# A change to a kernel

A Trainium2 kernel in raw Bass. Each change is traced through the code before it is run; then its result is given, and at the end why.

## The inputs

From the reference program:

~~~python
D_MODEL = 1024
BATCH = 1
SEQ = 256
DEPTH = 1
N_META = 16
GDN_HEADS = 8
GDN_DK = 128
GDN_DV = 128
CONV_WIDTH = 4
CHUNK = 64
ATT_HEADS = 8
ATT_KV_HEADS = 2
ATT_HD = 128
ATT_GROUP = ATT_HEADS // ATT_KV_HEADS
IDX_HEADS = 8
IDX_HD = 64
TOPK_MAX = 256
Q_BLOCK = 128
ROPE_THETA = 10000.0
D_FF = 4 * D_MODEL
EPS = 1e-6
GDN_QK_W = GDN_HEADS * GDN_DK
GDN_V_W = GDN_HEADS * GDN_DV
ATT_Q_W = ATT_HEADS * ATT_HD
ATT_KV_W = ATT_KV_HEADS * ATT_HD
SPLITS = (GDN_QK_W, GDN_QK_W, GDN_V_W, GDN_V_W, GDN_HEADS, GDN_HEADS,
          ATT_Q_W, ATT_KV_W, ATT_KV_W, IDX_HEADS * IDX_HD, IDX_HD, IDX_HEADS,
          D_MODEL, D_MODEL)
N_IN = sum(SPLITS)
DEPTH_2 = 2
N_A_LAYERS = DEPTH_2 // 2
N_B_LAYERS = DEPTH_2 - N_A_LAYERS
RET_HEADS = 4
RET_QK_DIM = D_MODEL // RET_HEADS
RET_V_DIM = 2 * RET_QK_DIM
RET_CHUNK = 128
DIFF_HEAD_DIM = 64
DIFF_HEADS = D_MODEL // (2 * DIFF_HEAD_DIM)
D_FF_2 = ((8 * D_MODEL // 3 + 127) // 128) * 128
CONV_WIDTH_2 = 3
ROPE_BASE = 10000.0
def setup_inputs(seed=0):
    out = dict(first_inputs(seed))
    for name, value in second_inputs(seed + 1).items():
        if name != "x":
            out[name + "_2"] = value
    return out
def setup_inputs(seed=0):
    import zlib
    import numpy as np
    out = dict(_drawn_inputs(seed))
    spreads = {}
    factors = {'post_mlp_norm': 2.693,
     'a_norm_post_2': 4.49,
     'kv_norm_2': 5.011,
     'b_norm_pre_2': 7.735,
     'b_norm_post_2': 63.671,
     'b_subln_2': 58.531,
     'ffn_norm_pre_2': 2.99,
     'ffn_norm_post_2': 4.402,
     'ffn_conv_b_2': 3.004}
    for name, (base, spread) in spreads.items():
        noise = np.random.default_rng([zlib.crc32(name.encode()), seed]).standard_normal(out[name].shape)
        drawn = base * np.exp(spread * noise) if base else spread * noise
        out[name] = __import__('jax').numpy.asarray(drawn.astype(out[name].dtype))
    for name, factor in factors.items():
        out[name] = (out[name] * factor).astype(out[name].dtype)
    return out
~~~

## The kernel

This version passes the check below. Parts that the changes do not touch are left out, as marked.

~~~python
import math
from contextlib import ExitStack
import numpy as np
import concourse.bass as bass
from concourse import mybir
F32 = mybir.dt.float32
F32R = mybir.dt.float32r
ALU = mybir.AluOpType
ACT = mybir.ActivationFunctionType
AX = mybir.AxisListType
P = 128
D = 1024
KT = D // P
NCOL = 256
META = 16
SEQ = 256
# ... lines 17 to 24 left out
FT2 = FF2 // P
# ... lines 26 to 28 left out
STREAM = [("small", 1), ("qkv", 12), ("iq", 2), ("av", 1), ("ak", 1), ("aq", 4), ("gb", 4), ("z", 4),
# ... lines 30 to 32 left out
FIRST = {}
_at = 0
for _name, _count in STREAM:
    FIRST[_name] = _at
# ... lines 37 to 84 left out
        self.eng, self.sem, self.n = eng, sem, 0
    def link(self, ins):
        ins.then_inc(self.sem, 1)
        self.n = self.n + 1
        self.eng.wait_ge(self.sem, self.n)
def slots(eng, name, step, body=4, chain=None, links=0, lead=0):
    first, count = FIRST[name], dict(STREAM)[name]
# ... lines 92 to 95 left out
        before = chain.n if chain else 0
# ... lines 97 to 105 left out
def program(nc, stream, params, const1, const2, x_in, x_tok, gains, y_out):
    ctx = ExitStack()
    with ctx:
        base = -(-nc.sbuf_base // 64) * 64
        arena = ctx.enter_context(nc.sbuf_tensor("arena", [P, (nc.sbuf_usable_end - base) // 4 - 32], F32))
        del arena
        def at(name, off, shape, dt=F32):
            return nc.alloc_sbuf_tensor_at(name, shape, dt, offset=base + off)
        RAW_N = 4
        raw = at("raw", 0, [P, RAW_N, KT, NCOL])
        wlo = at("wlo", 0, [P, RAW_N, KT, NCOL], F32R)
        whi = at("whi", 32768, [P, RAW_N, KT, NCOL], F32R)
# ... lines 118 to 125 left out
        eps = nxt("eps", [P, 3])
# ... lines 127 to 142 left out
        ss = nxt("ss", [P, 4])
        bs = nxt("bs", [P, 2])
        rc = nxt("rc", [P, 2])
# ... lines 146 to 155 left out
        HB = PC + 4 * NC1
        h = at("h", HB, [P, KT, T1])
        ht = at("ht", HB, [P, 2, D])
        B = HB + 8704
        xhi = at("xhi", B, [P, KT, T1], F32R)
        xlo = at("xlo", B + 8704, [P, KT, T1], F32R)
# ... lines 162 to 181 left out
        junk = at("junk", B + 92672, [P, D])
# ... lines 183 to 224 left out
        uhi = at("uhi", B + 17408, [P, 32, SEQ], F32R)
        ulo = at("ulo", B + 50176, [P, 32, SEQ], F32R)
# ... lines 227 to 231 left out
        ro = at("ro", B + 72704, [P, 4, 2, 512])
        rss = at("rss", B + 109568, [P, 2, 8])
        rjunk = at("rjunk", B + 110080, [P, 2, 512])
        rt1 = at("rt1", B + 99328, [P, 2, SEQ])
        rt2 = at("rt2", B + 101376, [P, 2, SEQ])
# ... lines 237 to 242 stand in the diff
        fy = at("fy", B + 70656, [P, 2, 2, SEQ])
        fs = at("fs", B + 66560, [P, 2, SEQ])
# ... lines 245 to 249 left out
        dv = at("dv", B + 50176, [P, 2, 1024])
# ... lines 251 to 262 left out
        PS = [ctx.enter_context(nc.psum_tensor(f"lin{n}", [P, 2, 512], F32)) for n in range(2)]
        AUX = [ctx.enter_context(nc.psum_tensor(f"aux{n}", [P, 512], F32)) for n in range(4)]
        def sem(name):
            return ctx.enter_context(nc.semaphore(name))
        w_loaded = [sem(f"w_loaded{r}") for r in range(RAW_N)]
        hi_ready = sem("hi_ready")
        lo_ready = sem("lo_ready")
        slot_done = sem("slot_done")
        pair_free = [sem(f"pair_free{n}") for n in range(2)]
# ... lines 272 to 285 left out
        def S(name):
            if name not in named:
                named[name] = sem(name)
            return named[name]
        filled = [0] * 4
        USE = {}
# ... lines 292 to 295 left out
        def fill(name):
            bank, n = USE[name]
# ... lines 298 to 300 left out
        def is_full(ins, name):
            ins.then_inc(aux_full[USE[name][0]], 1)
        def full(eng, name):
            bank, n = USE[name]
            eng.wait_ge(aux_full[bank], n)
            return AUX[bank]
        def is_free(ins, name):
            ins.then_inc(aux_free[USE[name][0]], 1)
        def pcol(name, n=0, count=1):
            return par[:, PCOL[name] + n:PCOL[name] + n + count]
        def pdyn(name, n, count=1):
# ... lines 312 to 316 left out
        ident = cst("ident")
# ... lines 318 to 356 left out
        for bank, name in ((0, "vt0_0"), (1, "kt0_0"), (2, "vt1_0"), (3, "kt1_0"), (0, "vt1_1"), (1, "kt1_1"),
                           (2, "gb0_0"), (3, "gb1_0"), (0, "gb1_1"), (1, "kk0_0"), (2, "kk1_0"), (3, "qk1_0"),
                           (0, "kk1_1"), (1, "qk1_1")):
# ... lines 360 to 371 left out
        for bank, name in ((2, "r1_0"), (0, "gb2_0"), (1, "gb2_1"), (3, "r1_1")):
# ... lines 373 to 375 left out
        for bank, name in ((2, "kk2_0"), (3, "qk2_0"), (0, "v1_0"), (1, "v1_1"), (2, "kk2_1"), (3, "qk2_1"),
                           (0, "vt2_0"), (1, "vt2_1"), (2, "o1_0"), (3, "s1_0"), (2, "o1_1"), (1, "s1_1")):
# ... lines 378 to 388 left out
        for bank, name in ((0, "v2_0"), (1, "v2_1"), (2, "o2_0"), (3, "o2_1")):
# ... lines 390 to 398 left out
        for hh in range(4):
            use(hh, f"rs{hh}")
        for hh in range(4):
# ... lines 402 to 413 left out
        for bank, name in ((1, "dw0"), (2, "dw1"), (3, "dp2"), (0, "dt6"), (1, "dt7"), (2, "dp3"), (3, "dw2"), (0, "dw3")):
            use(bank, name)
        use_turn("ffn1")
        def load_hi(s0, it):
            if s0 >= NSLOT:
                return
            nc.scalar.wait_ge(w_loaded[s0 % 4], 16 * (s0 // 4 + 1) + 16 * it)
            if s0 >= RAW_N:
                nc.scalar.wait_ge(slot_done, s0 - RAW_N + 1 + 4 * it)
            nc.scalar.copy(whi[:, s0 % 4], raw[:, s0 % 4]).then_inc(hi_ready, 1)
        def load_lo(s0, it):
            if s0 >= NSLOT:
                return
# ... lines 427 to 432 stand in the diff
            if u0 >= 2:
                nc.tensor.wait_ge(pair_free[u0 % 2], u0 // 2 + it * per)
        def mm3(out, s0, kt, cols, hi, lo, start, stop, swap=False):
            wh, wl = whi[:, s0 % 4, kt, cols], wlo[:, s0 % 4, kt, cols]
            if swap:
                trio = ((hi, wh), (hi, wl), (lo, wh))
            else:
                trio = ((wh, hi), (wh, lo), (wl, hi))
            for n, (a, b) in enumerate(trio):
                ins = nc.tensor.matmul(out, a, b, start=start and n == 0, stop=stop and n == 2)
            return ins
        def feature_slot(s0, pair, hi, lo, ready=None):
            T = hi.shape[-1]
            step = 2 if ready else KT
            for k1 in range(0, KT, step):
                if ready:
                    nc.tensor.wait_ge(S(ready), k1 // 2 + 1)
                for t in range(2):
                    for kt in range(k1, k1 + step):
# ... lines 452 to 470 stand in the diff
                ins = mm3(out, s0, kt, cols, hi[:, kt, t0:t0 + m], lo[:, kt, t0:t0 + m], kt == 0, kt == KT - 1,
                          swap=True)
            return ins
        POST = {"wout": "postmix", "down": "postmlp", "ro": "postret", "do": "postdiff", "fd0": "postffn0",
                "fd1": "postffn1"}
# ... lines 476 to 481 stand in the diff
        n = 0
        for name, count in STREAM:
# ... lines 484 to 496 stand in the diff
        def quarters(w, s0):
            return w[:, s0 % 4].rearrange("p (k a) n -> p k (a n)", a=2)
        def part_of(name, j):
# ... lines 500 to 514 stand in the diff
                        pair_in(u, 0, 0)
                    if name == "ro":
                        for t in range(2):
                            after(pe, f"rw{g}_{t}")
# ... lines 519 to 529 stand in the diff
                    ins.then_inc(S("tile_" + tag), 1)
                if behind and j == 0 and c:
                    behind()
        def turn_place(pre, kt):
# ... lines 534 to 571 stand in the diff
            for c in range(2):
                ins = nc.tensor.transpose(b[:, c * P:c * P + P], rcol[:, c:c + 1].to_broadcast([P, P]), ident)
            is_full(ins, "rstd_" + name)
# ... lines 575 to 585 left out
        def after(eng, name):
            bank, n = USE[name]
            eng.wait_ge(aux_free[bank], n)
        def pair_done(eng, u):
            eng.wait_ge(pair_free[u % 2], u // 2 + 1)
# ... lines 591 to 594 left out
        def _(sp):
# ... lines 596 to 599 left out
            sp.dma_start(raw[:, 0], stream[0]).then_inc(w_loaded[0], 16)
            sp.dma_start(raw[:, 1], stream[1]).then_inc(w_loaded[1], 16)
# ... lines 602 to 604 left out
            for s in range(2, 4):
                sp.dma_start(raw[:, s], stream[s]).then_inc(w_loaded[s], 16)
            sp.dma_start(c1[:, head:NC1], const1[:, head:NC1]).then_inc(c1_in, 16)
            with sp.Fori(1, NSLOT // 4) as it:
                for r in range(4):
                    sp.wait_ge(slot_done, it * 4 + (r - 3))
                    slot = stream[bass.ds(it * 4 + r, 1)].rearrange("o p k n -> (o p) k n")
                    sp.dma_start(raw[:, r], slot).then_inc(w_loaded[r], 16)
            for s in range(NSLOT // 4 * 4, NSLOT):
                sp.wait_ge(slot_done, s - 3)
                sp.dma_start(raw[:, s % 4], stream[s]).then_inc(w_loaded[s % 4], 16)
            sp.wait_ge(S("h_postffn1"), 4)
            sp.dma_start(y_out[:, 0], ht[:, 0]).then_inc(out_done, 16)
            for n in range(2):
                a = slice(n * 512, n * 512 + 512)
                sp.wait_ge(S("h_postffn1"), 7 + 2 * n)
                sp.dma_start(y_out[:, 1, a], ht[:, 1, a]).then_inc(out_done, 16)
            sp.wait_ge(out_done, 48)
        def pool_low(pool, first, end):
            for s in range(first, end):
                pool.wait_ge(lo_ready, s - 1)
                pool.wait_ge(hi_ready, s)
                nc.gpsimd.tensor_tensor(wlo[:, s % 4], raw[:, s % 4], whi[:, s % 4].bitcast(F32), ALU.subtract)\
                    .then_inc(lo_ready, 1)
# ... lines 629 to 631 left out
        def pool_body(pool, own):
# ... lines 633 to 640 left out
            pool.dma_start(ht[:], x_tok).then_inc(S("ht_in"), 16)
# ... lines 642 to 647 left out
            for k in range(2):
                def tail(s0, it, j):
# ... lines 650 to 657 left out
                    nc.gpsimd.tensor_tensor(flo[:, bass.ds(j + 4 * it, 1)], fu[:, s0 % 2].unsqueeze(1),
                                            fhi[:, bass.ds(j + 4 * it, 1)].bitcast(F32), ALU.subtract).then_inc(S("f_lo"), 1)
                slots(pool, f"fu{k}", tail)
                pool.wait_ge(S(["h_postret", "h_postdiff"][k]), 9)
                pool_gain(pool, f"fd{k}")
# ... lines 663 to 684 stand in the diff
                                                   scale=pcol("b_pre", kt))
                    ins.then_inc(S("x2hi"), 1)
# ... lines 687 to 692 stand in the diff
                a = slice(2 * c, 2 * c + 2)
                nc.scalar.copy(xhi[:, a], xf[:, a]).then_inc(S("xhi_mix"), 1)
        def act_layer_out(act, own, name, pre=None):
            tag, group, count = POST[name], GROUP[name], dict(STREAM)[name]
# ... lines 697 to 727 stand in the diff
            act.wait_ge(set_up, 1)
            nc.scalar.activation(gtmp[:, 2, 0, 1:2], eps[:, 0:1], ACT.Sqrt)
            for c in range(4):
# ... lines 731 to 733 left out
                nc.scalar.activation(sq[:, a], h[:, a], ACT.Square).then_inc(S("sq_mix"), 1)
# ... lines 735 to 739 left out
            act.wait_ge(slot_done, 1)
            nc.scalar.copy(ik[:], PS[0][:, 0, 0:T1])
            nc.scalar.copy(smf[0:24], PS[0][0:24, 1, 0:T1]).then_inc(pair_free[0], 1)
            load_hi(3, 0)
            act.wait_ge(par_in, 16)
            def conv(s0, it, j):
                u0 = pair_first["qkv"] + j
                if j % 4 == 0:
                    nc.scalar.activation(gtmp[:, 2, 0, 1:2], eps[:, 0:1], ACT.Silu)
                act.wait_ge(slot_done, s0 + 1 + 4 * it)
                for t in range(2):
                    col = (2 * j + t) * 4 + 3 + it * 32
                    ins = nc.scalar.activation(ctmp[:, u0 % 2, t], PS[u0 % 2][:, t, 0:T1], ACT.Copy,
                                               scale=pdyn("conv", col))
                ins.then_inc(S("conv_tap"), 1)
                load_hi(s0 + 3, it)
                act.wait_ge(pair_free[u0 % 2], u0 // 2 + 1 + 2 * it)
# ... lines 757 to 761 left out
            for name in ("wbg",):
                for j in range(4):
                    act.wait_ge(S("merged"), j + 1)
                    nc.scalar.copy(xhi[:, 2 * j:2 * j + 2, 0:SEQ], merged[:, 2 * j:2 * j + 2]).then_inc(S("mhi"), 1)
                    load_hi(FIRST[name] + j + 3, 0)
            act_layer_out(act, own, "wout", "mlp")
            def up(s0, it, j):
                u0 = pair_first["up"] + j
# ... lines 770 to 1131 left out
        def act_ffn(act, own, k):
# ... lines 1133 to 1135 left out
            def conv(s0, it, j):
                u0 = pair_first[f"fu{k}"] + j
# ... lines 1138 to 1144 left out
                for t in range(2):
                    ins = nc.scalar.activation(ft[:, p, t], fy[:, p, t], ACT.Identity,
                                               scale=pdyn(f"f_conv{k}", (t * FT2 + j) * 3 + 2 + 12 * it),
                                               bias=pdyn(f"f_bias{k}", t * FT2 + j + 4 * it))
# ... lines 1149 to 1155 left out
            last = FT2 - 1
            high((FIRST[f"fu{k}"] + last) % 2, slice(last, FT2), k * FT2 + last, 0)
            act_layer_out(act, own, f"fd{k}", "diff" if k == 0 else None)
        def dve_mix(dve, own):
            dve.wait_ge(gain_in, 16)
            for kt in range(KT):
                if kt % 4 == 0:
                    dve.wait_ge(x_loaded[kt // 4], 16)
                nc.vector.tensor_scalar(xg[:, kt], h[:, kt], pcol("pre_mix", kt), None, ALU.mult).then_inc(S("xg"), 1)
            after(dve, "norm_mix")
            own.link(nc.vector.reciprocal(rstd[:], rstd[:]))
            def low(c):
                dve.wait_ge(S("xhi_mix"), c + 1)
                a = slice(2 * c, 2 * c + 2)
                nc.vector.tensor_tensor(xlo[:, a], xf[:, a], xhi[:, a].bitcast(F32), ALU.subtract)\
                    .then_inc(S("xlo_mix"), 1)
# ... lines 1172 to 1183 left out
        def dve_layer_out(dve, own, name, pre=None):
            tag, group, count = POST[name], GROUP[name], dict(STREAM)[name]
            def gained(u, c, lo, hi, base):
                return nc.vector.tensor_tensor(yt[:, c, base + lo:base + hi], PS[u % 2][:, c, lo:hi],
                                               gp[:, base + lo:base + hi], ALU.mult)
# ... lines 1189 to 1250 stand in the diff
                    for q in range(2):
                        kt = 2 * b + q
                        ins = nc.vector.scalar_tensor_tensor(x2lo[:, kt], k[:, q * SEQ:q * SEQ + SEQ],
                                                             pcol("b_pre", kt), x2hi[:, kt].bitcast(F32), ALU.mult,
                                                             ALU.subtract)
# ... lines 1256 to 1262 stand in the diff
                load_lo(s0 + 3, it)
            slots(nc.vector, name, step)
        def dve_body(dve, own):
# ... lines 1266 to 1272 left out
            def conv(s0, it, j):
                u0 = pair_first["qkv"] + j
# ... lines 1275 to 1284 left out
                ins.then_inc(pair_free[u0 % 2], 1)
# ... lines 1286 to 1556 left out
            def residual(s, g):
                b = full(dve, f"r{s}_{g}")
                after(dve, f"vt{s}_{g}")
                for q in range(4):
                    hh = 4 * g + q
                    p_ = PROBLEMS[s][hh]
                    ins = nc.vector.scalar_tensor_tensor(vbs[s][:, hh], b[:, q * P:q * P + P], kgrow[:, p_:p_ + 1],
                                                         vbs[s][:, hh], ALU.mult, ALU.add)
                is_free(ins, f"r{s}_{g}")
# ... lines 1566 to 1733 left out
            def low(hh):
                for t in range(2):
                    dve.wait_ge(S("rhi"), 2 * hh + t + 1)
                    b = full(dve, f"rw{hh}_{t}")
                    a = slice(4 * hh, 4 * hh + 4)
                    is_free(nc.vector.tensor_tensor(rlo[:, a, t * P:t * P + P], wide(b[:], P),
                                                    rhi[:, a, t * P:t * P + P].bitcast(F32), ALU.subtract), f"rw{hh}_{t}")
# ... lines 1741 to 1893 left out
        def pe_body(pe):
# ... lines 1895 to 2066 left out
            gate_part(11, 0, 4)
            pe_first_level(pe, 1)
# ... lines 2069 to 2079 stand in the diff
                return mkv[:, base // 8 - 1]
            t0 = META + (s - 1) * P
            return qkv[:, base + q, t0:t0 + P]
# ... lines 2083 to 2261 left out
        def pe_head_sums(pe, name, parts, T, heads):
            b = fill(name)
            n = 0
            for src, sem_name, count in parts:
                pe.wait_ge(S(sem_name), count)
# ... lines 2267 to 2272 left out
        def pe_token_slot(name, s0, it, j, hi, lo):
            u0 = pair_first[name] + j
# ... lines 2275 to 2278 left out
            ins.then_inc(slot_done, 1)
        def pe_tokens(pe, name, hi, lo):
            slots(pe, name, lambda s0, it, j: pe_token_slot(name, s0, it, j, hi, lo))
        def pe_second(pe):
            x_hi, x_lo = xhi[:, :, 0:SEQ], xlo[:, :, 0:SEQ]
# ... lines 2284 to 2295 left out
            def product(hh):
# ... lines 2297 to 2299 left out
                banks = [fill(f"ro{hh}_{t}") for t in range(2)]
                ins = nc.tensor.matmul(banks[0][:], rp[:, hh, 0:P], rv[:, hh, 0], start=True, stop=True)
                is_full(ins, f"ro{hh}_0")
# ... lines 2303 to 2309 stand in the diff
                    for e in range(4):
# ... lines 2311 to 2344 stand in the diff
                            ins = mm3(PS[u % 2][:, c, 0:SEQ], s, kt, slice(c * P, c * P + P), xh[:, kt], xl[:, kt], kt == 0,
                                      kt == KT - 1)
                if 1 in halves:
                    ins.then_inc(slot_done, 1)
# ... lines 2349 to 2381 left out
            def heads_turned(n):
# ... lines 2383 to 2385 left out
                    after(pe, f"dp{n}")
                b = fill(f"dw{n}")
# ... lines 2388 to 2394 stand in the diff
                    slot_in(s, 0)
                    if g == 0:
                        pair_in(u, 0, 0)
                    for n in (2 * g, 2 * g + 1):
                        after(pe, f"dw{n}")
                wh, wl = quarters(whi, s), quarters(wlo, s)
                for kt in range(4 * g, 4 * g + 4):
                    xh, xl = (a[:, kt, c * P:c * P + P] for a in (dhi, dlo))
# ... lines 2403 to 2408 stand in the diff
                    ins.then_inc(S("tile_postdiff"), 1)
            project("dv", 0)
# ... lines 2411 to 2442 left out
            weighted(3)
            out_part(1, 0)
# ... lines 2445 to 2458 stand in the diff
            nc.gpsimd.memset(ones[:], 1.0)
            nc.gpsimd.memset(eps[:, 0:1], EPS)
# ... lines 2461 to 2483 left out
def halves_of(w):
    w = np.concatenate([w, np.zeros((-w.shape[0] % 512, D), w.dtype)])
    return w.reshape(-1, 4, P, 2, 512).transpose(3, 0, 2, 1, 4).reshape(-1, P, KT, NCOL)
# ... lines 2487 to 2494 left out
def constants():
# ... lines 2496 to 2499 left out
    c = {"ident": np.eye(P), "window": np.tile(np.arange(32) == 15, (P, 1)), "upper": up, "upper16": up & same16, "ones16": same16,
         "spread": (i[:, None] == i[None, :] % 16), "head": i[:, None] // 16 == np.arange(8)[None, :]}
# ... lines 2502 to 2509 left out
    for tag, dim in (("a", 128), ("i", 64)):
# ... lines 2511 to 2513 left out
        turn = np.zeros((P, P), f)
# ... lines 2515 to 2530 left out
def laid_out(v):
    w = v["w_in"][0]
    at = np.cumsum([0, 1024, 1024, 1024, 1024, 8, 8, 1024, 256, 256, 512, 64, 8, 1024, 1024])
# ... lines 2534 to 2537 left out
    parts = {"small": small, "qkv": w[:, 0:3072], "iq": iq, "av": av, "ak": ak, "aq": aq, "z": gz, "ga": gate_a,
# ... lines 2539 to 2543 left out
    for name, count in STREAM:
        if name[:2] == "fu":
            s = pairs_of(v["ffn_w_up_2"][int(name[2])])
        elif name == "dx":
# ... lines 2548 to 2555 stand in the diff
        made.append(s)
    cols = {"pre_mix": tiles_of(v["pre_mix_norm"][0]),
# ... lines 2558 to 2587 left out
~~~

## The check

Each version is built for the chip and then run in the instruction-level simulator with its race detector on. The run must end, and the outputs must be finite and agree with the reference within bounds. A version can fail by a data race, a semaphore race, a deadlock, NaN or inf, wrong values, a read of memory that it has not written, or a refusal by the build. The simulator fills memory that was never written with NaN and refuses most reads of bytes that still belong to an earlier tile.

## Change 1, to the kernel above

~~~diff
--- before.py
+++ after.py
@@ -237,6 +237,7 @@
         rcs = at("rcs", B + 103424, [P, 2, SEQ])
         rhi = at("rhi", B + 33792, [P, 16, SEQ], F32R)
         rlo = at("rlo", B + 17408, [P, 16, SEQ], F32R)
+        fx = at("fx", B + 115712, [P, 2, SEQ])
         fhi = at("fhi", B + 17408, [P, FT2, SEQ], F32R)
         flo = at("flo", B + 39936, [P, FT2, SEQ], F32R)
         ft = at("ft", B + 62464, [P, 2, 2, SEQ])
@@ -427,6 +428,11 @@
             nc.vector.wait_ge(hi_ready, s0 + 4 * it)
             nc.vector.tensor_tensor(wlo[:, s0 % 4], raw[:, s0 % 4], whi[:, s0 % 4].bitcast(F32),
                                     ALU.subtract).then_inc(lo_ready, 1)
+        def load_lo_half(s0, half):
+            nc.vector.wait_ge(hi_ready, s0)
+            a = slice(4 * half, 4 * half + 4)
+            ins = nc.vector.tensor_tensor(wlo[:, s0 % 4, a], raw[:, s0 % 4, a], whi[:, s0 % 4, a].bitcast(F32), ALU.subtract)
+            ins.then_inc(lo_ready if half else S("lo_head"), 1)
         def slot_in(s0, it):
             nc.tensor.wait_ge(lo_ready, s0 + 4 * it)
         def pair_in(u0, it, per):
@@ -452,19 +458,23 @@
                         ins = mm3(PS[pair][:, t, 0:T], s0, kt, slice(t * P, t * P + P), hi[:, kt], lo[:, kt], kt == 0,
                                   kt == KT - 1)
             return ins
-        def turned_slot(s0, pair, hi, lo, pre):
+        def tile_slot(s0, pair, hi, lo, pre, c, places):
+            a = slice(c * P, c * P + P)
+            out = PS[pair][:, c, SEQ:2 * SEQ] if LAYER_OF[pre] != "dx" else PS[pair][:, c, 0:SEQ]
             for kt in range(KT):
-                nc.tensor.wait_ge(S("xhi_" + pre), kt + 1)
-                for t in range(2):
-                    for n, w in enumerate((whi, wlo)):
-                        nc.tensor.matmul(PS[pair][:, t, 0:SEQ], w[:, s0 % 4, kt, t * P:t * P + P], hi[:, kt],
-                                         start=kt == 0 and n == 0, stop=False)
-                nc.tensor.wait_ge(S("xlo_" + pre), kt + 1)
-                for t in range(2):
-                    ins = nc.tensor.matmul(PS[pair][:, t, 0:SEQ], whi[:, s0 % 4, kt, t * P:t * P + P], lo[:, kt],
-                                           start=False, stop=kt == KT - 1)
-                if kt:
-                    turn_second(pre, kt + 3)
+                nc.tensor.wait_ge(S("xhi"), so_far(pre, 2 * KT, c * KT + kt + 1))
+                for n, w in enumerate((whi, wlo)):
+                    nc.tensor.matmul(out, hi[:, kt, a], w[:, s0 % 4, kt], start=kt == 0 and n == 0, stop=False)
+                nc.tensor.wait_ge(S("xlo"), so_far(pre, 2 * KT, c * KT + kt + 1))
+                ins = nc.tensor.matmul(out, lo[:, kt, a], whi[:, s0 % 4, kt], start=False, stop=kt == KT - 1)
+                for n in places.get(kt, ()):
+                    turn(pre, n, 1)
+            return ins
+        def product_turned(pair, pre):
+            nc.tensor.wait_ge(S("fx"), 2 * TILED.index(pre) + 2)
+            for t in range(2):
+                for c in range(2):
+                    ins = nc.tensor.transpose(PS[pair][:, t, c * P:c * P + P], fx[:, c, t * P:t * P + P], ident)
             return ins
         def token_slot(s0, out, hi, lo, cols, m, t0):
             for kt in range(KT):
@@ -476,6 +486,11 @@
         PRE_GAIN = {"mlp": "pre_mlp", "ret": "a_pre", "ffn0": "f_pre0", "diff": "kv", "ffn1": "f_pre1"}
         TAG_OF = {"mlp": "postmix", "ret": "postmlp", "ffn0": "postret", "diff": "postffn0", "ffn1": "postdiff"}
         H_SECOND = (5, 6, 7, 7, 8, 8, 9, 9)
+        EARLY_TURNS, LATE_TURNS = {5: (0, 1), 6: (2, 3)}, {1: (4, 5), 3: (6, 7)}
+        BOUNDARY = tuple(PRE_GAIN)
+        TILED = [pre for pre in BOUNDARY if pre != "diff"]
+        def so_far(pre, per, n):
+            return BOUNDARY.index(pre) * per + n
         LAYER_OF = {"mlp": "up", "ret": "rq", "ffn0": "fu0", "diff": "dx", "ffn1": "fu1"}
         GROUP = {"wout": 2, "down": 8, "ro": 4, "do": 2, "fd0": 6, "fd1": 6}
         pair_first = {}
@@ -484,13 +499,32 @@
             pair_first[name] = n
             n += count // GROUP.get(name, 1)
         def pe_layer(name, hi, lo, body=4, lead=0, ready=None, pre=None):
+            def tiled(s0, u0):
+                for c in range(2):
+                    tile_slot(s0, u0 % 2, hi, lo, pre, c, (EARLY_TURNS, LATE_TURNS)[c]).then_inc(S("product"), 1)
+            def behind_tiled(s0, u0):
+                nc.tensor.wait_ge(S("lo_head"), so_far(pre, 1, 1))
+                for k0, k1 in ((0, 2), (2, 4), (4, KT)):
+                    if k0 == 4:
+                        slot_in(s0, 0)
+                    for t in range(2):
+                        for kt in range(k0, k1):
+                            ins = mm3(PS[u0 % 2][:, t, 0:SEQ], s0, kt, slice(t * P, t * P + P), hi[:, kt], lo[:, kt],
+                                      kt == 0, kt == KT - 1)
+                    if k0 == 0:
+                        product_turned((u0 - 1) % 2, pre).then_inc(slot_done, 1)
+                        pe_spread(pre)
+                return ins
             def step(s0, it, j):
                 u0 = pair_first[name] + j
+                if pre and j == 1:
+                    pair_in(u0, it, body // 2)
+                    behind_tiled(s0, u0).then_inc(slot_done, 1)
+                    return
                 slot_in(s0, it)
                 pair_in(u0, it, body // 2)
                 if pre and j == 0:
-                    turned_slot(s0, u0 % 2, hi, lo, pre).then_inc(slot_done, 1)
-                    pe_spread(pre)
+                    tiled(s0, u0)
                 else:
                     feature_slot(s0, u0 % 2, hi, lo, ready=ready if j == 0 else None).then_inc(slot_done, 1)
             slots(nc.tensor, name, step, body, lead=lead)
@@ -500,15 +534,17 @@
             if name == "do":
                 return j % 2, j // 2
             return j // GROUP[name], j % GROUP[name]
-        def pe_post_layer(pe, name, hi, lo, ready, kts, count, behind=None):
+        def kt_group(name, half, g):
+            return (5, 0, 1, 2, 3, 4)[g] if name[:2] == "fd" and half else g
+        def pe_post_layer(pe, name, hi, lo, ready, kts, count, behind=None, pre=None):
             tag, group, last = POST[name], GROUP[name], dict(STREAM)[name] - 1
             order = [(j, c) for j in range(last + 1) for c in range(2)]
-            if name[:2] == "fd":
-                order[-4:] = (last - 1, 0), (last, 0), (last - 1, 1), (last, 1)
+            order[-4:] = (last - 1, 0), (last, 0), (last - 1, 1), (last, 1)
             for j, c in order:
                 s, g, half = FIRST[name] + j, j % group, j // group
                 u = pair_first[name] + half
-                end = min(4 * g + 4, kts)
+                first = 4 * kt_group(name, half, g)
+                end = min(first + 4, kts)
                 if c == 0:
                     slot_in(s, 0)
                     if g == 0:
@@ -519,11 +555,14 @@
                     else:
                         pe.wait_ge(S(ready), count(end))
                 wh, wl = quarters(whi, s), quarters(wlo, s)
-                for kt in range(4 * g, end):
+                for kt in range(first, end):
                     xh, xl = (a[:, kt, c * P:c * P + P] for a in (hi, lo))
                     for n, (a, b) in enumerate(((xh, wh), (xh, wl), (xl, wh))):
-                        ins = nc.tensor.matmul(PS[u % 2][:, c], a, b[:, kt - 4 * g], start=kt == 0 and n == 0,
-                                               stop=kt == kts - 1 and n == 2)
+                        ins = nc.tensor.matmul(PS[u % 2][:, c], a, b[:, kt - first],
+                                               start=g == 0 and kt == first and n == 0,
+                                               stop=g == group - 1 and kt == end - 1 and n == 2)
+                    if pre and (j, c, kt) == (last, 1, first):
+                        turn_first(pre)
                 if c:
                     ins.then_inc(slot_done, 1)
                 elif g == group - 1:
@@ -534,38 +573,31 @@
             if pre == "diff":
                 return kt // 2, kt % 2 * SEQ
             return kt % 4, kt // 4 * SEQ
+        def last_of_bank(pre, kt):
+            return kt % 2 == 1 if pre == "diff" else kt >= 4
         def turn(pre, kt, c):
             bank, at = turn_place(pre, kt)
-            return nc.tensor.transpose(AUX[bank][:, at + c * P:at + c * P + P], ht[:, c, kt * P:kt * P + P], ident)
-        def turn_second(pre, kt):
-            if kt >= KT:
-                return
-            if pre != "diff" and kt >= 4:
-                nc.tensor.wait_ge(S("xlo_" + pre), kt - 3)
-            nc.tensor.wait_ge(S("h_" + TAG_OF[pre]), H_SECOND[kt])
-            ins = turn(pre, kt, 1)
-            if kt < 4 if pre != "diff" else kt % 2 == 0:
-                ins.then_inc(S("turn_" + pre), 1)
+            nc.tensor.wait_ge(S("h_" + TAG_OF[pre]), H_SECOND[kt] if c else kt // 2 + 1)
+            ins = nc.tensor.transpose(AUX[bank][:, at + c * P:at + c * P + P], ht[:, c, kt * P:kt * P + P], ident)
+            if c and last_of_bank(pre, kt):
+                is_full(ins, f"turn_{pre}{bank}")
             else:
-                is_full(ins, f"turn_{pre}{turn_place(pre, kt)[0]}")
-        def pe_turn(pe, tag, pre):
+                ins.then_inc(S(f"turn{c}"), 1)
+        def turn_first(pre):
             for b in range(4):
                 fill(f"turn_{pre}{b}")
             for kt in range(KT):
-                if kt % 2 == 0:
-                    pe.wait_ge(S("h_" + tag), kt // 2 + 1)
                 turn(pre, kt, 0)
-            for kt in range(KT if pre == "diff" else 4):
-                turn_second(pre, kt)
-        def after_turn(eng, pre, kt):
-            bank = turn_place(pre, kt)[0]
-            if pre != "diff" and kt < 4:
-                eng.wait_ge(S("turn_" + pre), kt + 1)
+        def after_turn(eng, pre, kt, c):
+            if c and last_of_bank(pre, kt):
+                full(eng, f"turn_{pre}{turn_place(pre, kt)[0]}")
+            elif c:
+                eng.wait_ge(S("turn1"), so_far(pre, 4, kt // 2 + 1 if pre == "diff" else kt + 1))
             else:
-                full(eng, f"turn_{pre}{bank}")
-        def turned_tile(pre, kt):
+                eng.wait_ge(S("turn0"), so_far(pre, KT, kt + 1))
+        def turned_tile(pre, kt, c):
             bank, at = turn_place(pre, kt)
-            return AUX[bank][:, at:at + SEQ]
+            return AUX[bank][:, at + c * P:at + c * P + P]
         def pe_spread(name):
             nc.tensor.wait_ge(S("r_" + name), 1)
             b = fill("rstd_" + name)
@@ -663,22 +695,28 @@
                 if k == 0:
                     pool.wait_ge(S("dn_root"), 1)
                     pool_gain(pool, "do")
+        def act_tile(act, pre, c, kts):
+            for kt in kts:
+                after_turn(act, pre, kt, c)
+                nc.scalar.activation(xhi[:, kt, c * P:c * P + P], turned_tile(pre, kt, c), ACT.Copy,
+                                     scale=pcol(PRE_GAIN[pre], kt)).then_inc(S("xhi"), 1)
         def act_pre(act, own, pre):
             def squares(c):
                 return nc.scalar.activation(yt[:, c], ht[:, c], ACT.Square, accum_out=s2[:, c:c + 1])
-            act.wait_ge(S("h_" + TAG_OF[pre]), 4)
             squares(0)
-            for kt in range(KT):
-                after_turn(act, pre, kt)
-                nc.scalar.activation(xhi[:, kt, 0:SEQ], turned_tile(pre, kt), ACT.Copy, scale=pcol(PRE_GAIN[pre], kt))\
-                    .then_inc(S("xhi_" + pre), 1)
+            act_tile(act, pre, 1, range(0, 4))
+            if pre != "diff":
+                act.wait_ge(S("product"), 2 * TILED.index(pre) + 1)
+                u = pair_first[LAYER_OF[pre]]
+                nc.scalar.copy(fx[:, 0], PS[u % 2][:, 0, SEQ:2 * SEQ]).then_inc(S("fx"), 1)
+            act_tile(act, pre, 1, range(4, KT))
             own.link(squares(1))
             nc.scalar.activation(rcol[:], s2[:], ACT.Sqrt, scale=1.0 / D, bias=eps[:, 0:1]).then_inc(S("root_" + pre), 1)
             load_hi(FIRST[LAYER_OF[pre]] + 2, 0)
             if pre == "diff":
                 for b in range(4):
                     k = AUX[USE[f"turn_{pre}{b}"][0]]
-                    act.wait_ge(S("xlo_" + pre), 2 * b + 2)
+                    act.wait_ge(S("xlo"), so_far(pre, 2 * KT, KT + 2 * b + 2))
                     for q in range(2):
                         kt = 2 * b + q
                         ins = nc.scalar.activation(x2hi[:, kt], k[:, q * SEQ:q * SEQ + SEQ], ACT.Copy,
@@ -687,6 +725,13 @@
                 return
             k = full(act, "rstd_" + pre)
             is_free(nc.scalar.copy(rstd[:, 0:SEQ], k[:, 0:SEQ]), "rstd_" + pre)
+        def finished(name, j):
+            half, g = part_of(name, j)
+            if name == "do":
+                return ((0, 0), (1, 0), (0, 1), (1, 1)) if j == 3 else ()
+            return ((half, 0), (half, 1)) if g == GROUP[name] - 1 else ()
+        def squares_count(name, half, c):
+            return (2 * c + half if name == "do" else 2 * half + c) + 1
         def act_high_mix(act):
             for c in range(4):
                 act.wait_ge(S("xf_mix"), c + 1)
@@ -697,31 +742,29 @@
             if name != "do":
                 nc.scalar.activation(gtmp[:, 2, 0, 1:2], eps[:, 0:1], ACT.Sqrt)
             for j in range(count):
-                s = FIRST[name] + j
-                half, g = part_of(name, j)
-                u = pair_first[name] + half
-                if g == group - 1:
-                    for c in range(2):
-                        if c:
-                            act.wait_ge(slot_done, s + 1)
-                        else:
-                            act.wait_ge(S("tile_" + tag), half + 1)
-                        n = 2 * half + c
-                        nc.scalar.activation(junk[:, c * 512:c * 512 + 512], PS[u % 2][:, c], ACT.Square, accum_out=ss[:, n:n + 1])\
-                            .then_inc(S("ss_" + tag), 1)
-                        if half:
-                            act.wait_ge(S("ss_" + tag), n + 1)
-                            nc.scalar.activation(rc[:, c:c + 1], ss[:, n:n + 1], ACT.Sqrt, scale=1.0 / D,
-                                                 bias=bs[:, c:c + 1]).then_inc(S("root_" + tag), 1)
-                        if c == 0 and name == "do" and half == 0:
-                            load_hi(s + 3, 0)
-                        if c == 0 and name == "fd0" and half:
-                            load_hi(s + 2, 0)
-                    if half == 0:
-                        act.wait_ge(S("ss_" + tag), 2)
-                        own.link(nc.scalar.activation(bs[:], ss[:, 0:2], ACT.Identity, scale=1.0 / D, bias=eps[:, 0:1]))
-                if j < count - 1 and not (name == "do" and j % 2 == 0) and not (name == "fd0" and j == count - 2):
-                    load_hi(s + 3, 0)
+                for half, c in finished(name, j):
+                    if half and c and pre:
+                        act_tile(act, pre, 0, range(KT))
+                    u = pair_first[name] + half
+                    if c:
+                        s = FIRST[name] + (j - 1 + half if name == "do" else j)
+                        act.wait_ge(slot_done, s + 1)
+                    else:
+                        act.wait_ge(S("tile_" + tag), half + 1)
+                    n = 2 * half + c
+                    nc.scalar.activation(junk[:, c * 512:c * 512 + 512], PS[u % 2][:, c], ACT.Square,
+                                         accum_out=ss[:, n:n + 1]).then_inc(S("ss_" + tag), 1)
+                    act.wait_ge(S("ss_" + tag), squares_count(name, half, c))
+                    if half:
+                        nc.scalar.activation(rc[:, c:c + 1], ss[:, n:n + 1], ACT.Sqrt, scale=1.0 / D,
+                                             bias=bs[:, c:c + 1]).then_inc(S("root_" + tag), 1)
+                        if c == 0:
+                            load_hi(FIRST[name] + count + 1, 0)
+                    else:
+                        own.link(nc.scalar.activation(bs[:, c:c + 1], ss[:, n:n + 1], ACT.Identity, scale=1.0 / D,
+                                                      bias=eps[:, 0:1]))
+                if j < count - 2 and not (name == "do" and j % 2 == 0):
+                    load_hi(FIRST[name] + j + 3, 0)
             if pre:
                 act_pre(act, own, pre)
         def act_body(act, own):
@@ -1189,62 +1232,70 @@
             def residual(c, lo, hi):
                 nc.vector.scalar_tensor_tensor(ht[:, c, lo:hi], yt[:, c, lo:hi], rc[:, c:c + 1], ht[:, c, lo:hi],
                                                ALU.mult, ALU.add).then_inc(S("h_" + tag), 1)
-            def low(kt):
-                dve.wait_ge(S("xhi_" + pre), kt // 2 * 2 + 2 if pre == "diff" else kt + 1)
-                nc.vector.scalar_tensor_tensor(xlo[:, kt, 0:SEQ], turned_tile(pre, kt), pcol(PRE_GAIN[pre], kt),
-                                               xhi[:, kt, 0:SEQ].bitcast(F32), ALU.mult, ALU.subtract)\
-                    .then_inc(S("xlo_" + pre), 1)
+            def low(kt, c):
+                dve.wait_ge(S("xhi"), so_far(pre, 2 * KT, c * KT + kt + 1))
+                a = slice(c * P, c * P + P)
+                nc.vector.scalar_tensor_tensor(xlo[:, kt, a], turned_tile(pre, kt, c), pcol(PRE_GAIN[pre], kt),
+                                               xhi[:, kt, a].bitcast(F32), ALU.mult, ALU.subtract)\
+                    .then_inc(S("xlo"), 1)
+            def first_tile(u):
+                own.link(gained(u, 0, 0, 512, 512))
+                dve.wait_ge(S("root_" + tag), 1)
+                own.link(nc.vector.reciprocal(rc[:, 0:1], rc[:, 0:1]))
+                for b in range(4):
+                    residual(0, 256 * b, 256 * b + 256)
+                if pre:
+                    load_lo_half(FIRST[name] + count + 1, 0)
+            def second_tile(u):
+                gained(u, 1, 0, 256, 512)
+                dve.wait_ge(S("root_" + tag), 2)
+                own.link(nc.vector.reciprocal(rc[:, 1:2], rc[:, 1:2]))
+                residual(1, 0, 128)
+                residual(1, 128, 256)
+                residual(1, 256, 512)
+                gained(u, 1, 256, 512, 512).then_inc(pair_free[u % 2], 1)
+                pair_done(dve, u)
+                for b in (2, 3):
+                    if pre:
+                        low(2 * b - 4, 1)
+                        low(2 * b - 3, 1)
+                    residual(1, 256 * b, 256 * b + 256)
             for j in range(count):
-                s = FIRST[name] + j
-                half, g = part_of(name, j)
-                u = pair_first[name] + half
-                if g == group - 1:
-                    base = half * 512
-                    if half == 0:
+                for half, c in finished(name, j):
+                    u = pair_first[name] + half
+                    if (half, c) == (0, 0):
                         dve.wait_ge(S("gain_" + tag), 16)
                         dve.wait_ge(S("ht_in"), 16)
-                    dve.wait_ge(S("ss_" + tag), 2 * half + 1)
-                    own.link(gained(u, 0, 0, 512, base))
+                    if (half, c) == (1, 1) and pre:
+                        for kt in range(KT):
+                            low(kt, 0)
+                    dve.wait_ge(S("ss_" + tag), squares_count(name, half, c))
                     if half:
-                        dve.wait_ge(S("root_" + tag), 1)
-                        own.link(nc.vector.reciprocal(rc[:, 0:1], rc[:, 0:1]))
-                        for b in range(4):
-                            residual(0, 256 * b, 256 * b + 256)
-                    if name == "do" and half == 0:
-                        load_lo(s + 3, 0)
-                    dve.wait_ge(S("ss_" + tag), 2 * half + 2)
-                    if half == 0:
-                        gained(u, 1, 0, 512, base).then_inc(pair_free[u % 2], 1)
+                        (first_tile, second_tile)[c](u)
+                    elif c:
+                        gained(u, 1, 0, 512, 0).then_inc(pair_free[u % 2], 1)
                         pair_done(dve, u)
                     else:
-                        gained(u, 1, 0, 256, base)
-                        dve.wait_ge(S("root_" + tag), 2)
-                        own.link(nc.vector.reciprocal(rc[:, 1:2], rc[:, 1:2]))
-                        residual(1, 0, 128)
-                        residual(1, 128, 256)
-                        residual(1, 256, 512)
-                        gained(u, 1, 256, 512, base).then_inc(pair_free[u % 2], 1)
-                        pair_done(dve, u)
-                        for b in (2, 3):
-                            if pre and pre != "diff":
-                                low(2 * b - 4)
-                                low(2 * b - 3)
-                            residual(1, 256 * b, 256 * b + 256)
-                if (j < count - 2 or (j < count - 1 and name not in ("fd0", "do"))) and (name != "do" or j):
-                    load_lo(s + 3, 0)
+                        own.link(gained(u, 0, 0, 512, 0))
+                if j < count - 2 and (name != "do" or j):
+                    load_lo(FIRST[name] + j + 3, 0)
             if not pre:
                 return
-            for kt in range(0 if pre == "diff" else 4, KT):
-                low(kt)
+            for kt in range(4, KT):
+                low(kt, 1)
+            load_lo_half(FIRST[name] + count + 1, 1)
+            if pre != "diff":
+                u = pair_first[LAYER_OF[pre]]
+                dve.wait_ge(S("product"), 2 * TILED.index(pre) + 2)
+                nc.vector.tensor_copy(fx[:, 1], PS[u % 2][:, 1, SEQ:2 * SEQ]).then_inc(S("fx"), 1)
             dve.wait_ge(S("root_" + pre), 1)
             nc.vector.reciprocal(rcol[:], rcol[:]).then_inc(S("r_" + pre), 1)
+            dve.wait_ge(S("xlo"), so_far(pre, 2 * KT, 2 * KT))
             if pre != "diff":
-                dve.wait_ge(S("xlo_" + pre), KT)
                 for b in range(4):
                     is_free(nc.vector.tensor_scalar(top8[:, b:b + 1], ones[:, 0:1], 1.0, None, ALU.mult), f"turn_{pre}{b}")
-            if pre == "diff":
-                load_lo(s + 2, 0)
-                load_lo(s + 3, 0)
+            else:
+                load_lo(FIRST["dx"] + 2, 0)
                 for b in range(4):
                     dve.wait_ge(S("x2hi"), b + 1)
                     k = AUX[USE[f"turn_{pre}{b}"][0]]
@@ -1256,7 +1307,7 @@
                     is_free(ins, f"turn_{pre}{b}")
                 return
             if pre[:3] != "ffn":
-                load_lo(s + 3, 0)
+                load_lo(FIRST[name] + count + 2, 0)
             after(dve, "rstd_" + pre)
         def dve_idle_layer(name):
             def step(s0, it, j):
@@ -2069,11 +2120,9 @@
             gate_part(11, 4, 8)
             pe_gdn(pe)
             pe_layer("wbg", ghi, glo, ready="nglo")
-            pe_post_layer(pe, "wout", xhi, xlo, "mlo", KT, lambda end: end // 2)
-            pe_turn(pe, "postmix", "mlp")
+            pe_post_layer(pe, "wout", xhi, xlo, "mlo", KT, lambda end: end // 2, pre="mlp")
             pe_layer("up", xhi[:, :, 0:SEQ], xlo[:, :, 0:SEQ], lead=4, pre="mlp")
-            pe_post_layer(pe, "down", uhi, ulo, "ulo", 32, lambda end: end // 2)
-            pe_turn(pe, "postmlp", "ret")
+            pe_post_layer(pe, "down", uhi, ulo, "ulo", 32, lambda end: end // 2, pre="ret")
             pe_second(pe)
         def feat(s, base, q):
             if s == 0:
@@ -2303,7 +2352,7 @@
                 nc.tensor.matmul(banks[1][:], rp[:, hh, P:SEQ], rv[:, hh, 0], start=True, stop=False)
                 ins = nc.tensor.matmul(banks[1][:], rp[:, hh, SEQ:384], rv[:, hh, 1], start=False, stop=True)
                 is_full(ins, f"ro{hh}_1")
-            def turn(hh):
+            def heads_back(hh):
                 for t in range(2):
                     after(pe, f"ro{hh}_{t}")
                     b = fill(f"rw{hh}_{t}")
@@ -2311,34 +2360,34 @@
                         ins = nc.tensor.transpose(b[:, e * P:e * P + P], ro[:, hh, t, e * P:e * P + P], ident)
                     is_full(ins, f"rw{hh}_{t}")
             todo = {"gate": lambda j: pe_token_slot("rg", FIRST["rg"] + j, 0, j, x_hi, x_lo), "product": product,
-                    "turn": turn}
+                    "turn": heads_back}
             for name, n in RETENTION:
                 if name in todo:
                     todo[name](n)
-            pe_post_layer(pe, "ro", rhi, rlo, None, 16, None, behind=lambda: turn(3))
-            pe_turn(pe, "postret", "ffn0")
+            pe_post_layer(pe, "ro", rhi, rlo, None, 16, None, behind=lambda: heads_back(3), pre="ffn0")
             pe_ffn(pe, 0)
-            pe_turn(pe, "postffn0", "diff")
             def project(name, j, halves=(0, 1)):
                 i = DIFF.index((name, j))
                 s, u = FIRST["dx"] + i, pair_first["dx"] + i
                 if 0 in halves:
-                    slot_in(s, 0)
+                    if i == 1:
+                        pe.wait_ge(S("lo_head"), so_far("diff", 1, 1))
+                    else:
+                        slot_in(s, 0)
                     pair_in(u, 0, 0)
+                    if i == 0:
+                        for c in halves:
+                            ins = tile_slot(s, u % 2, x_hi, x_lo, "diff", c, (EARLY_TURNS, LATE_TURNS)[c])
+                        ins.then_inc(slot_done, 1)
+                        return
                     if name == "dq":
                         pe.wait_ge(aux_free[USE["turn_diff3"][0]], USE["turn_diff3"][1])
                 xh, xl = (x2hi, x2lo) if name == "dq" else (x_hi, x_lo)
                 for c in halves:
                     for kt in range(KT):
-                        if i == 0 and c == 0:
-                            pe.wait_ge(S("xhi_diff"), kt + 1)
-                            for n, w in enumerate((whi, wlo)):
-                                nc.tensor.matmul(PS[u % 2][:, 0, 0:NCOL], xh[:, kt, 0:P], w[:, s % 4, kt, 0:NCOL],
-                                                 start=kt == 0 and n == 0, stop=False)
-                            pe.wait_ge(S("xlo_diff"), kt + 1)
-                            nc.tensor.matmul(PS[u % 2][:, 0, 0:NCOL], xl[:, kt, 0:P], whi[:, s % 4, kt, 0:NCOL],
-                                             start=False, stop=kt == KT - 1)
-                        elif name == "dv":
+                        if i == 1 and kt == 4:
+                            slot_in(s, 0)
+                        if name == "dv":
                             ins = mm3(PS[u % 2][:, c, 0:NCOL], s, kt, slice(0, NCOL), xh[:, kt, c * P:c * P + P],
                                       xl[:, kt, c * P:c * P + P], kt == 0, kt == KT - 1, swap=True)
                         else:
@@ -2388,7 +2437,7 @@
                 for q in range(4):
                     ins = nc.tensor.transpose(b[:, q * P:q * P + P], dn[:, n, q], ident)
                 is_full(ins, f"dw{n}")
-            def out_part(j, c):
+            def out_part(j, c, turns=False):
                 half, g = part_of("do", j)
                 s, u = FIRST["do"] + j, pair_first["do"] + half
                 if c == 0:
@@ -2403,6 +2452,8 @@
                     for n, (a, b) in enumerate(((xh, wh), (xh, wl), (xl, wh))):
                         ins = nc.tensor.matmul(PS[u % 2][:, c], a, b[:, kt - 4 * g], start=kt == 0 and n == 0,
                                                stop=kt == KT - 1 and n == 2)
+                    if turns and kt == 4:
+                        turn_first("ffn1")
                 if c:
                     ins.then_inc(slot_done, 1)
                 elif g:
@@ -2445,14 +2496,13 @@
             heads_turned(2)
             heads_turned(3)
             out_part(1, 1)
-            for j in (2, 3):
-                out_part(j, 0)
-                out_part(j, 1)
-            pe_turn(pe, "postdiff", "ffn1")
+            for c in range(2):
+                out_part(2, c)
+                out_part(3, c, turns=c == 1)
             pe_ffn(pe, 1)
         def pe_ffn(pe, k):
             pe_layer(f"fu{k}", xhi[:, :, 0:SEQ], xlo[:, :, 0:SEQ], lead=2, pre=f"ffn{k}")
-            pe_post_layer(pe, f"fd{k}", fhi, flo, "f_lo", FT2, lambda end: FT2 * k + end)
+            pe_post_layer(pe, f"fd{k}", fhi, flo, "f_lo", FT2, lambda end: FT2 * k + end, pre=None if k else "diff")
         @block.gpsimd
         def _(pool):
             own = Chain(pool, pool_own)
@@ -2548,8 +2598,10 @@
             s = mixed_of(kv[:, 0:1024], v["b_w_q_2"][0], kv[:, 1024:2048])
         elif name == "do":
             s = turned_halves_of(parts[name])
-        elif name in ("wout", "down", "ro", "fd0", "fd1"):
+        elif name in ("wout", "down", "ro"):
             s = halves_of(parts[name])
+        elif name in ("fd0", "fd1"):
+            s = halves_of(parts[name])[[*range(6), 11, *range(6, 11)]]
         else:
             s = slots_of(parts[name])
         assert s.shape[0] == count, (name, s.shape, count)
~~~

### Trace

1. The hunks in order.
- `fx` [P,2,256] at B+115712.
- `load_lo_half`: splits a `wlo` slot, semaphores `lo_head`, `lo_ready`.
- `tile_slot`, `product_turned` replace `turned_slot`: output in `PS[pair][:, c, 256:512]` (0:256 for "dx"); shared `xhi`, `xlo`, `fx` counters.
- `EARLY_TURNS`, `LATE_TURNS`, `so_far`, `TILED`.
- `pe_layer`: `tiled`, `behind_tiled`, semaphore `product`.
- `pe_post_layer`: last four parts reordered for all names, `kt_group`, `turn_first`.
- `turn`, `after_turn`: [P,128] pieces of AUX banks, `turn0`, `turn1`.
- `act_tile`, `act_pre`, `finished`, `act_layer_out`: new order on ScalarE.
- `dve_layer_out`: `low(kt, c)`, `first_tile`, `second_tile`, copy into `fx[:, 1]`.
- Call sites, `project`, `out_part`, host permutation of "fd" slots.

2. Placement of column-0 turns. For "mlp", `turn_place` gives bank kt%4, offset kt//4·256. Column 0: kt0 in AUX0[0:128], kt4 in AUX0[256:384]. `turn_first` issues transposes kt 0..7, each `then_inc(S("turn0"), 1)`. ScalarE reads tile kt after `eng.wait_ge(S("turn0"), so_far(pre, KT, kt + 1))`. For "mlp" `so_far` adds 0, so the read of AUX0[0:128] needs turn0 ≥ 1 only. The transpose of kt4 writes AUX0[256:384], all 128 partitions, and waits on `h_postmix` ≥ 3 and nothing from ScalarE. Is the ScalarE read of AUX0 held back by some earlier wait until kt4 has landed?

3. ScalarE order in `act_layer_out("wout")`, count 4, group 2. `finished` yields (0,0),(0,1) at j=1 and (1,0),(1,1) at j=3. At (1,0): wait `tile_postmix` ≥ 2, Square, Sqrt giving `root_postmix` 1, `load_hi(FIRST+5)`. At (1,1): `act_tile(act, pre, 0, range(KT))` comes before `act.wait_ge(slot_done, s + 1)`. The `load_hi` waits for slot_done ≥ FIRST+5−4+1 = FIRST+2, met when slot j=1 ends, long before. TensorE order is (2,0),(3,0),(2,1),(3,1), and `turn_first` sits inside (3,1) after kt = 4. No wait in front of `act_tile` names turn0 ≥ 5. The copy of kt0 out of AUX0 and the transpose of kt4 into AUX0 are therefore unordered. The same holds for kt1/kt5 in AUX1, kt2/kt6 in AUX2, kt3/kt7 in AUX3.

4. Timing of that pair. VectorE runs `residual(0, 256*b, ...)` for b = 0..3, raising `h_postmix` to 1,2,3,4 one after another. If TensorE reaches `turn_first` after all four, the eight transposes run back to back and kt4 follows kt0 by four short matmuls, while ScalarE wakes on turn0 = 1 and reads AUX0. If it arrives earlier, kt4 waits for h = 3 while ScalarE and VectorE already work through banks 0..3: `low(0, 0)` waits only `xhi` ≥ 1 and reads AUX0 too. Either way the accesses are close in time. The Trainium skill, page "PSUM — Partial Sum Buffer", states that two engines on the same bank and quadrant at once collide even on disjoint columns, and that the guard must be by bank, not by address. The old code had no such pair: `after_turn` for kt < 4 waited on a column-1 turn issued after all eight column-0 turns, and for kt ≥ 4 `turn_second` waited `xlo ≥ kt − 3`. This is an unordered TensorE write against a ScalarE read of one bank.

5. ScalarE against VectorE on the same bank. `act_tile` kt4 reads AUX0[256:384] after turn0 ≥ 5. `low(0, 0)` reads AUX0[0:128] after `xhi` ≥ 1. ScalarE does not wait on `xlo`. The old wait `xlo ≥ kt − 3` before the turn chained these; it is removed. The PSUM page counts a ScalarE read against a VectorE read as a collision as well. Second unordered pair, met moments after the first.

6. Column-1 turns. In `tile_slot` c=0, turns 0,1 come after kt5's wait `xlo` ≥ 6, which covers readers of kt0, kt4 (AUX0) and kt1, kt5 (AUX1). Turns 2,3 come after `xlo` ≥ 7: AUX2 readers kt2, kt6 done; AUX3 reader kt7 (`xlo` = 8, `xhi` = 8) is not covered when turn 3 writes AUX3[128:256]. ScalarE's kt7 copy and `low(7, 0)` may overlap it. In c=1, turns 4,5 follow `xlo` ≥ 10, covering kt0, kt1 of column 1; turns 6,7 follow `xlo` ≥ 12. Those close. One more open pair on AUX3.

7. "diff" placement: bank kt//2, so kt0 and kt1 share AUX0. ScalarE reads kt0 at turn0 ≥ 25 (3·8+1) while the very next transpose, kt1, writes AUX0[256:384]. The same fault in a sharper form, met later.

8. Deadlock search at "mlp". VectorE `low(kt, 0)` waits `xhi` 1..8, from `act_tile`, which waits `turn0`, which waits h ≤ 4 from `first_tile`, issued earlier. `tile_slot` c=0 turns wait `H_SECOND` 5,6,7,7, raised by `second_tile`, which needs `ss` = 4 and `root` = 2; ScalarE gives these after slot_done of the last slot, already issued. `low(0,1)` needs `xhi` ≥ 9, from turn1 ≥ 1. Turn 4 needs h = 8, raised after `low(1,1)`; turn 6 needs h = 9, after `low(3,1)`. ScalarE waits `product` ≥ 1 between kt3 and kt4; c=0 ends without needing column 1's `xhi` or `xlo`. `fx` reaches 2 by VectorE after `product` ≥ 2. `pe_spread` waits `r_mlp`, raised after the `fx` copy. `slot_in` at k0 = 4 waits the second half from `load_lo_half(…, 1)`. No cycle appears.

9. Counts. `turn1` rises 4 per boundary (kt<4, or even kt for "diff"), matching `so_far(pre, 4, …)`. `xhi`, `xlo` rise 16 per boundary, `product` and `fx` 2 per entry of `TILED`; "diff" raises neither. `fx` has two incrementers, but the wait is for the full 2k+2, and ScalarE's increment precedes by the `xhi` chain. `lo_head` rises once per boundary.

10. `product_turned` writes `PS[pair][:, t, 0:256]` after `fx` ≥ 2k+2, both readers of that pair done. The product groups use banks c=0 and c=1 separately, each with `start` on kt 0. ScalarE reads bank 0 while TensorE writes bank 1: different banks. `fx` grows 2 KiB; the arena total cannot be formed from the printed lines.

11. "fd" order. Half 1 slots become 11,6,…,10, matching `kt_group` (5,0,1,2,3,4); `start` on g=0, `stop` on g=5, kt = 19. Consistent. The `load_hi`/`load_lo` totals for "do" depend on lines left out.

12. Weighing. The first open pair is at the "mlp" boundary: `act_tile` reading AUX0 at turn0 ≥ 1 against the kt4 transpose into AUX0, unordered on every schedule; steps 5 to 7 add further pairs, the "diff" one adjacent in time. The bytes are disjoint, so detection depends on bank-level conflict checking, which the check lists. Semaphore counts and values look sound. The forecast is a data race as a PSUM bank conflict.

Verdict before the run: it fails with a data race (chance of passing: 27 in 100).

### Result

The version failed with a data race.

~~~text
PsumBankConflict: PSUM bank conflict (core 0): Activation READ(aux0) and the earlier PE WRITE(aux0) both use PSUM bank 4, partitions 0-31, and nothing orders them: the earlier instruction is PE instruction #2547 and engine Activation is only synchronized with PE instructions through #2543.
Prior Instruction I-7755 :  PE Matmult wait:S[h_postmix]>=3 out=[dt.float32@aux0_set+256:[[512, 128], [1, 128]]] in=[dt.float32@c1_77_set:[[3080, 128], [1, 128]], dt.float32@ht_80_set+512:[[2048, 128], [1, 128]]] start_tensor_calc=True stop_tensor_calc=True is_transpose=True tile_size=(128, 128) tile_position=(0, 0)  update:S[turn0]++1
Current Instruction I-1104 : ACT Activation wait:S[turn0]>=1 out=[dt.float32r@xhi_81_set:[[2176, 128], [1, 128]]] in=[dt.float32@aux0_set:[[512, 128], [1, 128]], 0, dt.float32@par_52_set+105:[[778, 128], [1, 1]], 0] func=ActivationFunctionType.Copy  update:S[xhi]++1
~~~

## Trying a fix

Step 3 found it: I-1104 reads `aux0` after `turn0` ≥ 1 (PE #2543), while I-7755, PE #2547, kt4 at offset 256, follows `h_postmix` ≥ 3. Each bank needs one chain of accesses; steps 5 to 7's pairs, and diff's column 1, are mended likewise.

~~~diff
--- before.py
+++ after.py
@@ -467,7 +467,7 @@
                     nc.tensor.matmul(out, hi[:, kt, a], w[:, s0 % 4, kt], start=kt == 0 and n == 0, stop=False)
                 nc.tensor.wait_ge(S("xlo"), so_far(pre, 2 * KT, c * KT + kt + 1))
-                ins = nc.tensor.matmul(out, lo[:, kt, a], whi[:, s0 % 4, kt], start=False, stop=kt == KT - 1)
                 for n in places.get(kt, ()):
                     turn(pre, n, 1)
+                ins = nc.tensor.matmul(out, lo[:, kt, a], whi[:, s0 % 4, kt], start=False, stop=kt == KT - 1)
             return ins
         def product_turned(pair, pre):
@@ -487,5 +487,5 @@
         TAG_OF = {"mlp": "postmix", "ret": "postmlp", "ffn0": "postret", "diff": "postffn0", "ffn1": "postdiff"}
         H_SECOND = (5, 6, 7, 7, 8, 8, 9, 9)
-        EARLY_TURNS, LATE_TURNS = {5: (0, 1), 6: (2, 3)}, {1: (4, 5), 3: (6, 7)}
+        EARLY_TURNS, LATE_TURNS = {5: (0, 1), 6: (2,), 7: (3,)}, {1: (4, 5), 3: (6, 7)}
         BOUNDARY = tuple(PRE_GAIN)
         TILED = [pre for pre in BOUNDARY if pre != "diff"]
@@ -576,4 +576,8 @@
         def last_of_bank(pre, kt):
             return kt % 2 == 1 if pre == "diff" else kt >= 4
+        def bank_end(pre, kt, c):
+            if pre == "diff":
+                return kt // 2 * 2 + 2
+            return kt + 1 if c else kt % 4 + 5
         def turn(pre, kt, c):
             bank, at = turn_place(pre, kt)
@@ -590,10 +594,10 @@
                 turn(pre, kt, 0)
         def after_turn(eng, pre, kt, c):
-            if c and last_of_bank(pre, kt):
+            if c and (pre == "diff" or last_of_bank(pre, kt)):
                 full(eng, f"turn_{pre}{turn_place(pre, kt)[0]}")
             elif c:
-                eng.wait_ge(S("turn1"), so_far(pre, 4, kt // 2 + 1 if pre == "diff" else kt + 1))
+                eng.wait_ge(S("turn1"), so_far(pre, 4, kt + 1))
             else:
-                eng.wait_ge(S("turn0"), so_far(pre, KT, kt + 1))
+                eng.wait_ge(S("turn0"), so_far(pre, KT, bank_end(pre, kt, 0)))
         def turned_tile(pre, kt, c):
             bank, at = turn_place(pre, kt)
@@ -1234,5 +1238,5 @@
                                                ALU.mult, ALU.add).then_inc(S("h_" + tag), 1)
             def low(kt, c):
-                dve.wait_ge(S("xhi"), so_far(pre, 2 * KT, c * KT + kt + 1))
+                dve.wait_ge(S("xhi"), so_far(pre, 2 * KT, c * KT + bank_end(pre, kt, c)))
                 a = slice(c * P, c * P + P)
                 nc.vector.scalar_tensor_tensor(xlo[:, kt, a], turned_tile(pre, kt, c), pcol(PRE_GAIN[pre], kt),
~~~

Column 0 of a bank is now fully written before ScalarE reads it, and fully read by ScalarE before VectorE does; turn 3 follows `xlo` ≥ 8. Counts are unchanged. The longer waits close no cycle: column-0 turns need only `first_tile`, and column-1 `low` for kt below 4 still waits kt + 1. The open risks are a hidden fault around `fx` at B+115712 or in semaphores whose lines are left out. Chance of passing: 77 in 100.

The patched version passed the check.

The pass confirms that the fault is cured in the simulator, not on a chip. Outside "diff", kt0's copy can no longer run beside the column-0 transposes of kt1 to kt4. Step 6's AUX3 pair was already closed, so the `EARLY_TURNS` and `places` hunks were not needed. "still waits kt + 1" is false for "diff", where `bank_end` gives `kt // 2 * 2 + 2`. "need only `first_tile`" omits the `fill` calls, whose bodies are partly left out.

## Why change 1 failed

The rule that decides the case comes from the Trainium skill, page "PSUM — Partial Sum Buffer": two engines on one bank and quadrant must be ordered even on disjoint columns. Before the change, the reader of a first tile waited on a column-1 turn issued after all eight column-0 turns, so both column-0 writes of its bank came first.

By that page an overlap on a chip raises a collision error and returns wrong data; not run on a chip.

The trace in hindsight. Step 2 named the exact pair, and step 3 found that no earlier wait covers it. Step 6 is false about AUX3: turn 3 also waits `h_postmix` ≥ `H_SECOND[3]` = 7, raised by `residual(1, 256, 512)`, which VectorE issues after `low(7, 0)`, and `low(7, 0)` waits `xhi` ≥ 8. Both kt7 readers therefore precede that write, and step 12 counts one pair too many.

Step 4 is wrong on one detail: VectorE cannot be reading the banks while kt4 waits for h = 3, because `low(0, 0)` follows all four `residual(0, …)` calls of `first_tile`; its read of AUX0 is still unordered against the kt4 transpose. Step 12 is also wrong that the check lists bank-level checking: its text names only a data race, and it is the message that shows disjoint columns being checked by bank.

The further pairs of steps 5 and 7 are not in the message; the patched version closes both with `bank_end`, in the `xhi` wait of `low` and the `turn0` wait of `after_turn`. Step 9 matched the `turn1` count but missed that for "diff" ScalarE could read an even kt of column 1 while the next turn wrote the same bank; the patched version waits there with `full`. Step 10's arena total and step 11's "do" load totals rested on left-out lines; the patch leaves them untouched, and it passes in the simulator.

To carry over. When a change moves a PSUM reader's wait onto an earlier producer, list every access by another engine to that same bank and the same 32-partition quadrants, whatever the columns, and check that each is ordered either before the read or after it.
